# A change to a kernel

A Trainium2 kernel in raw Bass for eight cores. Each change is traced through the code before it is run; then its result is given, and at the end why.

## The inputs

From the reference program:

~~~python
D_MODEL = 2048
BATCH = 4
SEQ = 2048
DEPTH = 1
DEC_BATCH = 128
DEC_SEQ = 4
GLA_HEADS = 4
GLA_DK_TOTAL = D_MODEL // 2
GLA_DV_TOTAL = D_MODEL
GLA_DK = GLA_DK_TOTAL // GLA_HEADS
GLA_DV = GLA_DV_TOTAL // GLA_HEADS
GLA_GATE_RANK = 16
GLA_GATE_TAU = 16.0
GLA_CHUNK = 16
CONV_CHANNELS = D_MODEL
CONV_WIDTH = 31
D_FF = 4 * D_MODEL
NORM_EPS = 1e-6
IN_SPLIT = (GLA_DK_TOTAL, GLA_DK_TOTAL, GLA_DV_TOTAL, GLA_DV_TOTAL, GLA_GATE_RANK,
            CONV_CHANNELS, CONV_CHANNELS, D_MODEL, D_MODEL)
D_IN = sum(IN_SPLIT)
def setup_inputs(seed: int = 0) -> dict:
    key = jax.random.key(seed)
    ks = jax.random.split(key, 24)
    nrm = jax.random.normal
    f32 = jnp.float32
    L = DEPTH
    return {
        "x_prompt": nrm(ks[0], (BATCH, SEQ, D_MODEL), f32),
        "x_sample": nrm(ks[1], (DEC_BATCH, DEC_SEQ, D_MODEL), f32),
        "state_gla": 2.0 * nrm(ks[2], (L, DEC_BATCH, GLA_HEADS, GLA_DK, GLA_DV), f32),
        "state_conv": 0.5 * nrm(ks[3], (L, DEC_BATCH, CONV_WIDTH - 1, CONV_CHANNELS), f32),
        "w_in": nrm(ks[4], (L, D_MODEL, D_IN), f32) * D_MODEL ** -0.5,
        "w_a2": nrm(ks[5], (L, GLA_GATE_RANK, GLA_DK_TOTAL), f32) * GLA_GATE_RANK ** -0.5,
        "b_a": 0.1 * nrm(ks[6], (L, GLA_DK_TOTAL), f32),
        "g_gla_norm": 1.0 + 0.1 * nrm(ks[7], (L, GLA_DV), f32),
        "w_o_gla": nrm(ks[8], (L, GLA_DV_TOTAL, D_MODEL), f32) * GLA_DV_TOTAL ** -0.5,
        "w_dw": nrm(ks[9], (L, CONV_WIDTH, CONV_CHANNELS), f32) * CONV_WIDTH ** -0.5,
        "b_dw": 0.02 * nrm(ks[10], (L, CONV_CHANNELS), f32),
        "g_ln": 1.0 + 0.1 * nrm(ks[11], (L, CONV_CHANNELS), f32),
        "b_ln": 0.02 * nrm(ks[12], (L, CONV_CHANNELS), f32),
        "w_pw2": nrm(ks[13], (L, CONV_CHANNELS, D_MODEL), f32) * CONV_CHANNELS ** -0.5,
        "w_out": nrm(ks[14], (L, D_MODEL, D_MODEL), f32) * D_MODEL ** -0.5,
        "g_norm1": 1.0 + 0.1 * nrm(ks[15], (L, D_MODEL), f32),
        "g_norm2": 1.0 + 0.1 * nrm(ks[16], (L, D_MODEL), f32),
        "w_ff1": nrm(ks[17], (L, D_MODEL, D_FF), f32) * D_MODEL ** -0.5,
        "w_ff2": nrm(ks[18], (L, D_FF, D_MODEL), f32) * D_FF ** -0.5,
        "g_final": 1.0 + 0.1 * nrm(ks[19], (D_MODEL,), f32),
    }
~~~

## The kernel

This version passes the check below. Parts that the changes do not touch are left out, as marked.

~~~python
import contextlib
import numpy as np
import concourse.bass as bass
import concourse.mybir as mybir
from concourse.bass_utils import run_bass_kernel_spmd
F32 = mybir.dt.float32
BF16 = mybir.dt.bfloat16
AF = mybir.ActivationFunctionType
ALU = mybir.AluOpType
D = 2048
DIN = 14352
NT = 1088
# ... lines 13 to 15 left out
    0, 128, 256, 384, 512, 576, 640, 704, 720, 736, 738)
K_ID32 = 866
# ... lines 18 to 23 stand in the diff
    def __init__(self, nc, name, step=1):
        self.sem = nc.alloc_semaphore(name)
        self.step = step
        self.n = 0
        self.value = {}
    def plan(self, key):
        self.n += self.step
        self.value[key] = self.n
    def at(self, key):
        return self.sem, self.value[key]
    def end(self):
        return self.sem, self.n
class Banks:
    def __init__(self):
        self.of = {}
        self.before = {}
        self.now = {}
        self.turn = 0
    def put(self, key, bank, done, out):
        done.plan(key)
        self.of[key] = bank
        self.before[key] = self.now.get(bank)
        self.now[bank] = (out, key)
    def ring(self, key, n, done, out):
        self.put(key, self.turn % n, done, out)
        self.turn += 1
def build_program():
    nc = bass.Bass("TRN2", target_bir_lowering=False)
    def din(name, shape):
        return nc.dram_tensor(name, list(shape), F32, kind="ExternalInput").ap()
    def dout(name, shape):
        return nc.dram_tensor(name, list(shape), F32, kind="ExternalOutput").ap()
    x_main = din("x_main", [1024, D])
    x_pre = din("x_pre", [1024, D])
    x_smp = din("x_smp", [64, D])
# ... lines 59 to 68 left out
    w_out = din("w_out", [D, D])
    g_n1 = din("g_n1", [1, D])
    g_n2 = din("g_n2", [1, D])
    g_fin = din("g_fin", [1, D])
# ... lines 73 to 78 stand in the diff
    sc_p = dout("sc_p", [30, D])
    sg_s = dout("sg_s", [16, 4, 256, 512])
    sc_s = dout("sc_s", [16, 30, D])
    w_in_v = w_in.rearrange("(kc p) n -> p kc n", p=128)
# ... lines 83 to 86 left out
    w_ff2_v = w_ff2.rearrange("(kc p) n -> p kc n", p=128)
    sc_v = sc_in.rearrange("(sq sl) r c -> (sl r) sq c", sl=4)
    AW = 16512
    R1 = AW + 32768
    R2 = R1 + 34816
    R3 = R2 + 34816
    R4 = R3 + 34816
    R5 = R4 + 34816
    AC = R5 + 18432
    size = {F32: 4, BF16: 2}
    def at(name, off, shape, dt):
        return nc.alloc_sbuf_tensor_at(name, [128] + list(shape), dt, offset=off)[:]
    def several(name, off, n, shape, dt):
        step = -(-int(np.prod(shape)) * size[dt] // 32) * 32
        return [at("%s%d" % (name, i), off + i * step, shape, dt) for i in range(n)]
    wslot = several("wslot", AW, 2, (16, 512), BF16)
    cst = at("cst", AC, (CW,), F32)
    ident_b = at("ident_b", AC + 3616, (128,), BF16)
# ... lines 105 to 108 left out
    eps_t = at("eps_t", AC + 10784, (1,), F32)
# ... lines 110 to 117 left out
    bank = [nc.alloc_psum_tensor("bank%d" % i, [128, 512], F32)[:] for i in range(5)]
    bankOS = nc.alloc_psum_tensor("bankOS", [128, 512], F32)[:]
    tbank = [nc.alloc_psum_tensor("tbank%d" % i, [128, 1024], BF16)[:] for i in range(2)]
    pbank = bank + [bankOS] + tbank
# ... lines 122 to 146 left out
    qk, vv = [], []
# ... lines 148 to 165 left out
    on = several("on", R4 + 10752, 2, (512,), BF16)
# ... lines 167 to 185 left out
    mixT = at("mixT", R4, (16, NT), BF16)
# ... lines 187 to 189 left out
    m2_sb = at("m2_sb", R5 + 6144, (512,), F32)
    t1 = several("t1_", R5 + 8192, 2, (512,), F32)
# ... lines 192 to 209 stand in the diff
    pj = Tally(nc, "s_pe_proj")
    pja = Tally(nc, "s_act_read_proj")
# ... lines 212 to 216 left out
    ld_w = [Tally(nc, "s_ld_w%d" % i, 16) for i in range(2)]
    ld_gb = Tally(nc, "s_ld_gain", 16)
    ld_x = [Tally(nc, "s_ld_x%d" % i, 16) for i in range(2)]
    ss_a = Tally(nc, "s_act_stat")
    h_ok = Tally(nc, "s_dve_h")
# ... lines 222 to 248 left out
    ga_ok = Tally(nc, "s_act_gate")
    m1_ok = Tally(nc, "s_dve_m1")
# ... lines 251 to 257 stand in the diff
        loads.append((("wk", h), [(w_in_v[:, :, C_K + h * 256:C_K + (h + 1) * 256], 0, 256)]))
        loads.append((("wv", h), [(w_in_v[:, :, C_V + h * 512:C_V + (h + 1) * 512], 0, 512)]))
    for h in range(4):
        loads.append((("qk", h), [(w_in_v[:, :, C_Q + h * 256:C_Q + (h + 1) * 256], 0, 256),
# ... lines 262 to 273 left out
    for q in range(4):
        loads.append((("out", q), [(w_out_v[:, :, q * 512:(q + 1) * 512], 0, 512)]))
    for g in range(8):
        for half in range(2):
            c0 = g * 1024 + half * 512
# ... lines 279 to 285 stand in the diff
        for _ in parts:
            ld_w[i % 2].plan(key)
# ... lines 288 to 293 stand in the diff
    def put_t(key, out):
        B.put(key, T0 + tn[0] % 2, mm, out)
        tn[0] += 1
        out.plan(key)
    def ring(key, out, n=NB):
        B.ring(key, n, mm, out)
        out.plan(key)
# ... lines 301 to 313 left out
    for tb in range(8):
# ... lines 315 to 318 left out
        for tb in range(8):
# ... lines 320 to 342 left out
        for tb in range(9):
            proj_bank(("qk", h, tb), qk_out(tb))
        for tb in range(9):
# ... lines 346 to 369 left out
        for tb in range(8):
# ... lines 371 to 407 left out
        for kind in ("ga", "wo"):
# ... lines 409 to 441 left out
    for q in range(4):
        for c in range(4):
            for t in range(3):
                ring(("gb", q, c, t), rda)
        for c in range(4):
# ... lines 447 to 466 stand in the diff
    for k in range(6):
        ld_c.plan("all")
# ... lines 469 to 475 stand in the diff
            ld_x[b % 2].plan((k, b))
    def plan_rms(n, k):
        for b in range(n):
            for what in ("sum", "ln", "r"):
                ss_a.plan((k, b, what))
            if k == "y":
                y_ok.plan(b)
            else:
                h_ok.plan((k, b))
# ... lines 485 to 490 left out
        for tb in range(8):
# ... lines 492 to 495 left out
    for h in range(4):
        s_bf.plan((h, 0))
        for tb in (8, 0, 1, 2, 3, 4, 5, 6, 7):
# ... lines 499 to 504 left out
        for tb in range(8):
# ... lines 506 to 512 left out
                s0_bf.plan((h, s))
                s0_st[s % 2].plan((h, s))
# ... lines 515 to 522 stand in the diff
    st_sc.plan("old")
# ... lines 524 to 537 left out
    for t in range(3):
        for cc in range(16):
# ... lines 540 to 550 stand in the diff
            e.wait_ge(*out.at(last))
    def group(e, key, out, pairs):
        n = len(pairs)
        for i, (l, r) in enumerate(pairs):
            ins = e.matmul(out, lhsT=l, rhs=r, start=(i == 0), stop=(i == n - 1))
        ins.then_inc(mm.sem, 1)
        return ins
    def last_group(key):
# ... lines 559 to 566 stand in the diff
            return ("sb_", 2 * i + 1)
        if kind in ("ga", "wo", "gb", "pw"):
# ... lines 569 to 575 stand in the diff
            e.wait_ge(*h_ok.at((k, b)))
            for g in range(4):
                key = (name, b, g)
                free(e, key)
                tb_ = pbank[B.of[key]]
                for j in range(4):
                    ins = e.transpose(out=tb_[:, j * 128:j * 128 + T], in_=hs[b % 2][0:T, (4 * g + j) * 128:(4 * g + j + 1) * 128],
                                      identity=ident_b[0:T, 0:T])
                ins.then_inc(mm.sem, 1)
    def pe_prefix(e):
        e.wait_ge(*ld_c.end())
        e.wait_ge(*ld_walr.end())
        e.wait_ge(*c_ready.end())
# ... lines 589 to 596 left out
        def pproj(h, tb):
            ws, vs = slot(("wk", h)), slot(("wv", h))
# ... lines 599 to 626 left out
        for tb in range(8):
# ... lines 628 to 651 left out
        for i, (c0, n) in enumerate(TG):
# ... lines 653 to 877 left out
    def pe_mix(e):
        for u in mixing:
# ... lines 880 to 889 left out
            elif u[0] == "st":
# ... lines 891 to 895 left out
                for cc in (2 * j, 2 * j + 1):
                    e.matmul(bankOS[:, 0:n], lhsT=onesm_b, rhs=cb[:, cc, c0:c0 + n], start=(cc == 0), stop=(cc == 15))
                    e.wait_ge(*sq_ok.at((t, cc)))
                    ins = e.matmul(bank[4][:, 0:n], lhsT=onesm_b, rhs=sq[cc % 2][:, 0:n], start=(cc == 0), stop=(cc == 15))
                ins.then_inc(mm.sem, 1)
        barrier(e, 5)
        for q in range(4):
            for kind in ("gb", "pw"):
                ws = slot((kind, q))
                e.wait_ge(*ld_w[slot_of[(kind, q)]].at((kind, q)))
                rhs = hT if kind == "gb" else cb
                for c in range(4):
                    for t, (c0, n) in enumerate(TG):
                        key = (kind, q, c, t)
# ... lines 910 to 957 stand in the diff
        e.wait_ge(*ss_a.at((k, b, "ln")))
        e.activation(out=s[0:T, 2:3], in_=s[0:T, 1:2], func=AF.Exp, scale=-0.5).then_inc(ss_a.sem, 1)
    def act_rms(e, k, n, xsrc, junk, ss, dst, name):
        def s1(b):
            if b >= 4:
                e.wait_ge(*h_ok.at((k, b - 4)))
            if k == "f":
                act_rms_stat(e, k, b, x1[b], junk, ss)
            else:
                e.wait_ge(*ld_x[b % 2].at((k, b)))
                act_rms_stat(e, k, b, xsrc[b % 2], junk, ss)
        s1(0)
        s1(1)
        for b in range(n):
            T = rows(b)
            if b + 2 < n:
                s1(b + 2)
            for g in (1, 3):
                key = (name, b, g)
                e.wait_ge(*mm.at(key))
                e.activation(out=dst[:, 4 * g:4 * g + 4, b * 128:b * 128 + T],
                             in_=pbank[B.of[key]][:, 0:512].rearrange("p (a b) -> p a b", a=4)[:, :, 0:T],
                             func=AF.Copy).then_inc(rda.sem, 1)
# ... lines 981 to 1019 left out
        for tb in range(8):
# ... lines 1021 to 1035 left out
        seq = [(h, tb) for h in range(4) for tb in (8, 0, 1, 2, 3, 4, 5, 6, 7)]
# ... lines 1037 to 1111 left out
        for kind in ("qk", "v"):
# ... lines 1113 to 1186 left out
    def act_mix(e):
        for u in mixing:
# ... lines 1189 to 1202 left out
            elif u[0] == "fin":
# ... lines 1204 to 1208 left out
                e.activation(out=mean_sb[:, 0:n], in_=bankOS[:, 0:n], func=AF.Copy).then_inc(ln_m.sem, 1)
                e.wait_ge(*ln_v.at(t))
                e.activation(out=m2_sb[:, 0:n], in_=m2_sb[:, 0:n], func=AF.Ln, bias=eps_t).then_inc(ln_r.sem, 1)
                e.wait_ge(*ln_r.at(("ln", t)))
                if t:
                    e.wait_ge(*t2_ok.at(("ap", t - 1, 15)))
                e.activation(out=rstd_sb[:, 0:n], in_=m2_sb[:, 0:n], func=AF.Exp, scale=-0.5).then_inc(ln_r.sem, 1)
            elif u[0] == "ap":
# ... lines 1217 to 1219 left out
                e.activation(out=cb[:, cc, c0:c0 + n], in_=t2[cc % 2][:, 0:n], func=AF.Silu,
                             scale=vecT[:, 16 + cc:17 + cc], bias=vecT[:, 32 + cc:33 + cc]).then_inc(cb_ok.sem, 1)
        barrier(e, 5)
        for q in range(4):
            for c in range(4):
                for t, (c0, n) in enumerate(TG):
                    key = ("gb", q, c, t)
                    e.wait_ge(*mm.at(key))
# ... lines 1228 to 1253 stand in the diff
            e.wait_ge(*ss_a.at((k, b, "r")))
            if b >= 2:
                e.wait_ge(*mm.at((name, b - 2, 3)))
            x = x1[b] if k == "f" else xsrc[b % 2]
            e.scalar_tensor_tensor(out=hs[b % 2][0:T, :], in0=x[0:T, :], scalar=ss[b % 4][0:T, 2:3], in1=gb[0:T, :],
                                   op0=ALU.mult, op1=ALU.mult).then_inc(h_ok.sem, 1)
        e.wait_ge(*ld_gb.at(k))
        s2(0)
        for b in range(n):
            T = rows(b)
            if b + 1 < n:
                s2(b + 1)
            for g in (0, 2):
                key = (name, b, g)
                e.wait_ge(*mm.at(key))
                e.tensor_copy(out=dst[:, 4 * g:4 * g + 4, b * 128:b * 128 + T],
                              in_=pbank[B.of[key]][:, 0:512].rearrange("p (a b) -> p a b", a=4)[:, :, 0:T]).then_inc(rdd.sem, 1)
    def dve_prefix(e):
        e.wait_ge(*ld_c.end())
        e.memset(eps_t, EPS).then_inc(c_ready.sem, 1)
# ... lines 1274 to 1303 left out
        for tb in range(8):
# ... lines 1305 to 1328 left out
        for i, (c0, n) in enumerate(TG):
# ... lines 1330 to 1449 left out
        for kind in ("qk", "v"):
# ... lines 1451 to 1530 left out
    def dve_mix(e):
        for u in mixing:
# ... lines 1533 to 1549 left out
            elif u[0] == "ap":
# ... lines 1551 to 1559 left out
                e.tensor_tensor(out=t2[cc % 2][:, 0:n], in0=t1[cc % 2][:, 0:n], in1=rstd_sb[:, 0:n], op=ALU.mult).then_inc(t2_ok.sem, 1)
        barrier(e, 5)
        for q in range(4):
            for c in range(4):
                fc = q * 4 + c
                for t, (c0, n) in enumerate(TG):
                    key = ("pw", q, c, t)
                    e.wait_ge(*mm.at(key))
                    e.wait_ge(*rda.at(("gb", q, c, t)))
                    i = (c * 3 + t) % 2
# ... lines 1570 to 1619 stand in the diff
            if i >= 2:
                last = last_group(loads[i - 2][0])
                e.wait_ge(*(pj if last[0] in ("qk", "v", "g") else mm).at(last))
            for src, c0, n in parts:
                dst = slot4(key) if c0 < 0 else wslot[i % 2][:, :, c0:c0 + n]
                e.dma_start(out=dst, in_=src).then_inc(ld_w[i % 2].sem, 16)
# ... lines 1626 to 1630 left out
        for h in range(4):
# ... lines 1632 to 1634 left out
            for s in range(16):
# ... lines 1636 to 1641 left out
                e.tensor_scalar(out=Ktm[s % 2][0:64, :], in0=ktS[0:64, :], scalar1=cst[0:64, K_RM + s:K_RM + s + 1], scalar2=None,
                                op0=ALU.mult).then_inc(ktm_ok.sem, 1)
            if h < 3:
# ... lines 1645 to 1650 stand in the diff
        e.dma_start(out=cst, in_=consts).then_inc(ld_c.sem, 16)
        e.dma_start(out=w_a2b[0:16, :], in_=w_a2).then_inc(ld_c.sem, 16)
        e.dma_start(out=w_a2b[16:17, :], in_=b_a).then_inc(ld_c.sem, 16)
        e.dma_start(out=ggn_b, in_=ggn[0:1, :].broadcast_to([128, 512])).then_inc(ld_c.sem, 16)
        e.dma_start(out=vecT, in_=vec_t).then_inc(ld_c.sem, 16)
        e.dma_start(out=wdwT, in_=wdw_t).then_inc(ld_c.sem, 16)
        e.dma_start(out=p_gb, in_=g_n1[0:1, :].broadcast_to([128, D])).then_inc(ld_gb.sem, 16)
        for b in range(8):
            if b >= 2:
                e.wait_ge(*h_ok.at(("p", b - 2)))
            e.dma_start(out=p_x[b % 2], in_=x_pre[b * 128:(b + 1) * 128, :]).then_inc(ld_x[b % 2].sem, 16)
        barrier(e, 0)
        barrier(e, 1)
        e.dma_start(out=m_gb, in_=g_n1[0:1, :].broadcast_to([128, D])).then_inc(ld_gb.sem, 16)
        for b in range(9):
            T = rows(b)
            if b >= 2:
                e.wait_ge(*h_ok.at(("m", b - 2)))
            src = x_main[b * 128:(b + 1) * 128, :] if b < 8 else x_smp
            e.dma_start(out=m_x[b % 2][0:T, :], in_=src).then_inc(ld_x[b % 2].sem, 16)
# ... lines 1671 to 1711 left out
            e.dma_start(out=sc_s[s, 26:30, :], in_=utm[4 * s:4 * s + 4, :]).then_inc(st_sc.sem, 16)
# ... lines 1713 to 1732 stand in the diff
    with nc.Block() as block:
# ... lines 1734 to 1763 left out
def _consts():
    c = np.zeros((128, CW), np.float32)
    c[:, K_ID:K_ID + 128] = np.eye(128, dtype=np.float32)
    j = np.arange(128)[:, None]
    i = np.arange(128)[None, :]
    c[:, K_TRI:K_TRI + 128] = np.where(j <= i, -1.0 / 16, 0.0)
    c[:, K_TRIU:K_TRIU + 128] = np.where(j > i, -1.0 / 16, 0.0)
    c[:, K_MASK:K_MASK + 128] = np.where(j <= i, 1.0, 0.0)
    js = np.arange(64)[:, None]
    is_ = np.arange(64)[None, :]
    same = (js // 4) == (is_ // 4)
    c[:64, K_TRIS:K_TRIS + 64] = np.where(same & (js <= is_), -1.0 / 16, 0.0)
    c[:64, K_TRIUS:K_TRIUS + 64] = np.where(same & (js > is_), -1.0 / 16, 0.0)
    c[:64, K_MASKS:K_MASKS + 64] = np.where(same & (js <= is_), 1.0, 0.0)
    rm = (np.arange(64)[:, None] // 4) == np.arange(16)[None, :]
    c[:64, K_RM:K_RM + 16] = rm
    c[:64, K_SEL:K_SEL + 16] = rm * (-1.0 / 16)
    c[:, K_LAST:K_LAST + 2] = -1.0 / 16
# ... lines 1782 to 1787 stand in the diff
    global _NC
    f = lambda a: np.ascontiguousarray(np.asarray(a, dtype=np.float32))
# ... lines 1790 to 1796 left out
    wdw_t.reshape(32, D)[0:31] = f(w_dw)[0]
    wdw_t = np.ascontiguousarray(wdw_t.transpose(1, 4, 2, 3, 0)).reshape(128, 16, 4, 8)
    shared = {
# ... lines 1800 to 1806 stand in the diff
    for c in range(8):
        b, half = c // 2, c % 2
# ... lines 1809 to 1825 left out
~~~

## The check

Each version is built for the chip and then run in the instruction-level simulator with its race detector on. The run must end, and the outputs must be finite and agree with the reference within bounds. A version can fail by a data race, a semaphore race, a deadlock, NaN or inf, wrong values, a read of memory that it has not written, or a refusal by the build. The simulator fills memory that was never written with NaN and refuses most reads of bytes that still belong to an earlier tile. The race detector takes semaphore waits and drains, with what follows from them, as order. Queue order serves between TensorE's matmuls and transposes, except in the row-tile case below; on another engine it does not order a compute instruction's write after an earlier compute instruction's read, whatever the distance. It also counts as data races, when nothing orders them, two engines on one PSUM bank and 32-partition quadrant, reads included; two matmuls from different row tiles of one tiling mode into one bank and quadrant; and two Pool instructions in which different Q7 cores both read or both write the same 16 partitions, the cores being counted from each operand's start partition. A wait on an engine's compute instruction covers its earlier compute instructions. Most reads of SBUF or PSUM bytes last written under another tensor's name are refused, padding included.

## Change 1, to the kernel above

~~~diff
--- before.py
+++ after.py
@@ -18,6 +18,13 @@
 CW = 898
 TG = ((0, 512), (512, 512), (1024, 64))
 NB = 5
+OUT_TB = (4, 5, 6, 7, 0, 1, 2, 3)
+F_SEQ = (4, 8, 5, 6, 7, 0, 1, 2, 3)
+F1_FIRST = ([(j, t) for t in (1, 0, 2) for j in range(4)] + [(j, t) for j in range(4, 8) for t in (1, 0, 2)])
+F1_REST = [(j, t) for j in range(8) for t in range(3)]
+F1_ALL = [(g, j, t) for g in range(8) for j, t in (F1_REST if g else F1_FIRST)]
+TURN_OUT = {7: (4,), 0: (5,), 1: (8, 6), 2: (7,), 3: (0,)}
+TURN_F1 = {0: 1, 1: 2, 2: 3}
 def rows(tb):
     return 128 if tb < 8 else 64
 class Tally:
@@ -73,6 +80,7 @@
     w_ff1 = din("w_ff1", [D, 4 * D])
     w_ff2 = din("w_ff2", [4 * D, D])
     consts = din("consts", [128, CW])
+    pair_in = din("pair", [128, 128])
     y_main = dout("y_main", [1024, D])
     y_smp = dout("y_smp", [64, D])
     sg_p = dout("sg_p", [4, 256, 512])
@@ -192,18 +200,22 @@
     t2 = several("t2_", R5 + 12288, 2, (512,), F32)
     sgb = at("sgb", R5, (4, NT), BF16)
     m1 = several("m1_", R5 + 8704, 2, (512,), F32)
-    x1 = several("x1_", R1, 4, (D,), F32) + several("x1_2", R2, 4, (D,), F32) + [at("x1_8", R3, (D,), F32)]
+    x1 = several("x1_", R1, 4, (D,), F32) + several("x1_2", R2, 4, (D,), F32)
+    x1p = at("x1p", R3, (1024,), F32)
     hfT = at("hfT", R4, (16, NT), BF16)
-    f_gb = at("f_gb", R3 + 8192, (D,), F32)
+    f_gb = at("f_gb", R3 + 4096, (D,), F32)
+    f_gbp = at("f_gbp", R3 + 12288, (1024,), F32)
     f_h = several("f_h", R3 + 16384, 2, (D,), BF16)
-    f_junk = at("f_junk", R3 + 24576, (D,), BF16)
-    f_ss = several("f_ss", R3 + 28672, 4, (4,), F32)
-    xs = several("xs", R3 + 28800, 2, (512,), F32)
+    f_ss = several("f_ss", R3 + 24576, 4, (4,), F32)
+    xs = several("xs", R3 + 24832, 2, (512,), F32)
     fT = at("fT", R5, (8, NT), BF16)
-    y_gb = at("y_gb", R3 + 8192, (D,), F32)
-    yo = [at("yo0", R3 + 16384, (D,), F32)] + several("yo_", R4, 3, (D,), F32)
-    y_junk = at("y_junk", R3 + 24576, (D,), BF16)
-    y_ss = several("y_ss", R3 + 28672, 4, (4,), F32)
+    whome = at("whome", R3 + 4096, (16, 512), BF16)
+    pair = at("pair_sb", AC + 11040, (128,), F32)
+    y_gb = at("y_gb", AC + 14112, (D,), F32)
+    y_gbp = at("y_gbp", R3 + 28928, (1024,), F32)
+    y_junk = at("y_junk", R4, (D,), BF16)
+    y_ss = several("y_ss", R3 + 33024, 4, (4,), F32)
+    pss = [at("pss%d" % i, R3 + 33152 + 32 * i, (2,), F32) for i in range(2)]
     mm = Tally(nc, "s_pe_group")
     rda = Tally(nc, "s_act_read_bank")
     rdd = Tally(nc, "s_dve_read_bank")
@@ -251,7 +263,10 @@
     mix_ok = Tally(nc, "s_dve_mix")
     ld_x1 = [Tally(nc, "s_ld_x1_%d" % i, 16) for i in range(9)]
     xs_ok = Tally(nc, "s_act_xs")
-    st_y = [Tally(nc, "s_st_y%d" % i, 16) for i in range(4)]
+    st_y = Tally(nc, "s_st_y", 16)
+    pss_z = Tally(nc, "s_dve_pss_zero")
+    ld_pair = Tally(nc, "s_ld_pair", 16)
+    ld_f2z = Tally(nc, "s_ld_w_home", 16)
     y_ok = Tally(nc, "s_dve_y")
     loads = []
     for h in range(4):
@@ -279,7 +294,8 @@
             loads.append((("f1", g, half), [(w_ff1_v[:, :, c0:c0 + 512], 0, 512)]))
         for half in range(2):
             k0 = g * 8 + half * 4
-            loads.append((("f2", g, half), [(w_ff2_v[:, k0:k0 + 4, :], -1, 0)]))
+            if (g, half) != (7, 1):
+                loads.append((("f2", g, half), [(w_ff2_v[:, k0:k0 + 4, :], -1, 0)]))
     slot_of = {}
     for i, (key, parts) in enumerate(loads):
         slot_of[key] = i % 2
@@ -288,6 +304,8 @@
     def slot(key):
         return wslot[slot_of[key]]
     def slot4(key):
+        if key == ("f2", 7, 1):
+            return whome.rearrange("p a b -> p (a b)").rearrange("p (a b) -> p a b", a=4)
         return wslot[slot_of[key]].rearrange("p a b -> p (a b)").rearrange("p (a b) -> p a b", a=4)
     B = Banks()
     tn = [0]
@@ -447,20 +465,41 @@
             for t in range(3):
                 ring(("pw", q, c, t), rdd)
                 m1_ok.plan((q, c, t))
+    def plan_fT(b):
+        if b == 8:
+            put_t(("fT", 8, 0), rda)
+        else:
+            put_t(("fT", b, 0), rdd)
+            put_t(("fT", b, 1), rda)
     for cg in range(4):
-        for tb in range(9):
+        if cg % 2:
+            ring(("outp", cg // 2), rdd)
+        for tb in OUT_TB:
             ring(("out", cg, tb), rdd)
-    for b in range(9):
-        for g in range(4):
-            put_t(("fT", b, g), rdd if g % 2 == 0 else rda)
+            if cg == 3:
+                if tb == 5:
+                    ring(("pair", "f"), rda)
+                for b in TURN_OUT.get(tb, ()):
+                    plan_fT(b)
     for g in range(8):
-        for j in range(8):
-            for t in range(3):
-                ring(("f1", g, j, t), rdd)
-        for half in range(2):
-            for tb in range(9):
-                for cg in range(4):
-                    ring(("f2", g, half, tb, cg), rdd)
+        for n, (j, t) in enumerate(F1_REST if g else F1_FIRST):
+            ring(("f1", g, j, t), rdd)
+            if g == 0 and n in TURN_F1:
+                plan_fT(TURN_F1[n])
+        if g < 7:
+            for half in range(2):
+                for tb in range(8):
+                    for cg in range(4):
+                        ring(("f2", g, half, tb, cg), rdd)
+                for q in range(2):
+                    ring(("f2p", g, half, q), rdd)
+    for q in range(2):
+        ring(("f2p", 7, 1, q), rdd)
+    for tb in range(8):
+        for cg in range(4):
+            ring(("f2", 7, 1, tb, cg), rdd)
+        if tb == 0:
+            ring(("pair", "y"), rda)
     for k in range(10):
         for _ in range(4):
             bar.plan(k)
@@ -469,7 +508,9 @@
     ld_walr.plan("all")
     for _ in range(4):
         c_ready.plan("all")
-    for k in ("p", "m", "f", "y"):
+    for k in ("p", "m"):
+        ld_gb.plan(k)
+    for k in ("f", "f", "f", "y", "y", "y"):
         ld_gb.plan(k)
     for n, k in ((8, "p"), (9, "m")):
         for b in range(n):
@@ -515,8 +556,24 @@
         for what in ("sum", "ln", "r"):
             ss_a.plan(("o", h, 8, what))
         st_sgp.plan(h)
-    plan_rms(9, "f")
-    plan_rms(9, "y")
+    for k, seq in (("f", F_SEQ), ("y", (8, 0, 1, 2, 3, 4, 5, 6, 7))):
+        for b in seq:
+            (y_ok if k == "y" else h_ok).plan(b if k == "y" else (k, b))
+    for b in (8, 4, 80, 5, 6, 7, 0, 1, 2, 3):
+        if b != 80:
+            ss_a.plan(("f", b, "sum"))
+        if b != 8:
+            ss_a.plan(("f", b % 72, "ln"))
+            ss_a.plan(("f", b % 72, "r"))
+    for k in ((8, "sum"), (0, "sum"), (0, "ln"), (0, "r"), (8, "ln"), (8, "r")):
+        ss_a.plan(("y",) + k)
+    for b in range(1, 8):
+        for what in ("sum", "ln", "r"):
+            ss_a.plan(("y", b, what))
+    pss_z.plan(0)
+    pss_z.plan(1)
+    ld_pair.plan(0)
+    ld_f2z.plan(0)
     for i in range(2):
         sct_z.plan(i)
         ub_z.plan(i)
@@ -540,11 +597,12 @@
             sq_ok.plan((t, cc))
     for tb in range(9):
         ld_x1[tb].plan(0)
-        st_y[tb % 4].plan(tb)
-    for g in range(8):
-        for j in range(8):
-            for t in range(3):
-                xs_ok.plan((g, j, t))
+        st_y.plan(tb)
+        if tb == 8:
+            ld_x1[tb].plan(0)
+            st_y.plan(tb)
+    for u in F1_ALL:
+        xs_ok.plan(u)
     def free(e, key):
         if B.before[key] is not None:
             out, last = B.before[key]
@@ -559,8 +617,10 @@
         kind, i = key[0], key[1]
         if kind in ("wk", "wv"):
             return ("p" + kind[1], i, 7)
-        if kind in ("qk", "v", "out"):
+        if kind in ("qk", "v"):
             return (kind, i, 8)
+        if kind == "out":
+            return (kind, i, OUT_TB[-1]) if i % 2 else ("outp", i // 2)
         if kind == "g":
             return (kind, i, 3, 2)
         if kind == "glu":
@@ -569,7 +629,7 @@
             return (kind, i, 3, 2)
         if kind == "f1":
             return (kind, i, key[2] * 4 + 3, 2)
-        return (kind, i, key[2], 8, 3)
+        return ("f2p", i, key[2], 1)
     def pe_transpose_rms(e, k, n, hs, name):
         for b in range(n):
             T = rows(b)
@@ -910,48 +970,106 @@
                         free(e, key)
                         group(e, key, pbank[B.of[key]][:, 0:n],
                               [(ws[:, kc, c * 128:(c + 1) * 128], rhs[:, kc, c0:c0 + n]) for kc in range(16)])
-        barrier(e, 6)
     def pe_mlp(e):
+        def turn(b):
+            e.wait_ge(*h_ok.at(("f", b)))
+            src = f_h[F_SEQ.index(b) % 2]
+            for g in range(1 if b == 8 else 2):
+                key = ("fT", b, g)
+                free(e, key)
+                for j in range(8):
+                    ins = e.transpose(out=pbank[B.of[key]][:, j * 128:(j + 1) * 128],
+                                      in_=src[:, (8 * g + j) * 128:(8 * g + j + 1) * 128], identity=ident_b)
+                ins.then_inc(mm.sem, 1)
+        def pair_sum(k, i):
+            e.wait_ge(*ss_a.at((k, 8, "sum")))
+            key = ("pair", k)
+            free(e, key)
+            group(e, key, pbank[B.of[key]][:, 0:2], [(pair, pss[i])])
+        def side_by_side(key, pairs):
+            free(e, key)
+            bk = pbank[B.of[key]]
+            n = len(pairs)
+            for i, (l, left, right) in enumerate(pairs):
+                e.matmul(bk[0:64, :], lhsT=l, rhs=left, start=(i == 0), stop=(i == n - 1))
+                ins = e.matmul(bk[64:128, :], lhsT=l, rhs=right, start=(i == 0), stop=(i == n - 1))
+            ins.then_inc(mm.sem, 1)
+        e.wait_ge(*m1_ok.end())
+        e.wait_ge(*pss_z.end())
+        e.wait_ge(*ld_pair.end())
         for cg in range(4):
             ws = slot(("out", cg))
             e.wait_ge(*ld_w[slot_of[("out", cg)]].at(("out", cg)))
-            for tb in range(9):
-                T = rows(tb)
+            if cg % 2:
+                w0 = slot(("out", cg - 1))
+                side_by_side(("outp", cg // 2), [(mixT[:, kc, 1024:1088], w0[:, kc, :], ws[:, kc, :]) for kc in range(16)])
+            for tb in OUT_TB:
                 key = ("out", cg, tb)
                 free(e, key)
-                group(e, key, pbank[B.of[key]][0:T, :],
-                      [(mixT[:, kc, tb * 128:tb * 128 + T], ws[:, kc, :]) for kc in range(16)])
-        barrier(e, 7)
-        pe_transpose_rms(e, "f", 9, f_h, "fT")
-        e.wait_ge(*rdd.at(("fT", 8, 2)))
-        e.wait_ge(*rda.at(("fT", 8, 3)))
+                group(e, key, pbank[B.of[key]],
+                      [(mixT[:, kc, tb * 128:(tb + 1) * 128], ws[:, kc, :]) for kc in range(16)])
+                if cg == 3:
+                    if tb == 5:
+                        pair_sum("f", 0)
+                    for b in TURN_OUT.get(tb, ()):
+                        turn(b)
         for g in range(8):
-            for half in range(2):
-                wkey = ("f1", g, half)
+            for n, (j, t) in enumerate(F1_REST if g else F1_FIRST):
+                wkey = ("f1", g, j // 4)
                 ws = slot(wkey)
-                e.wait_ge(*ld_w[slot_of[wkey]].at(wkey))
-                for c in range(4):
-                    for t, (c0, n) in enumerate(TG):
-                        key = ("f1", g, half * 4 + c, t)
-                        free(e, key)
-                        group(e, key, pbank[B.of[key]][:, 0:n],
-                              [(ws[:, kc, c * 128:(c + 1) * 128], hfT[:, kc, c0:c0 + n]) for kc in range(16)])
+                c = j % 4
+                c0, w = TG[t]
+                if n in (0, 12):
+                    e.wait_ge(*ld_w[slot_of[wkey]].at(wkey))
+                if g == 0 and n in (0, 4, 8):
+                    b = {0: 7, 4: 3, 8: 8}[n]
+                    if b < 8:
+                        e.wait_ge(*rdd.at(("fT", b, 0)))
+                        e.wait_ge(*rda.at(("fT", b, 1)))
+                    else:
+                        e.wait_ge(*rda.at(("fT", 8, 0)))
+                key = ("f1", g, j, t)
+                free(e, key)
+                group(e, key, pbank[B.of[key]][:, 0:w],
+                      [(ws[:, kc, c * 128:(c + 1) * 128], hfT[:, kc, c0:c0 + w]) for kc in range(16)])
+                if g == 0 and n in TURN_F1:
+                    turn(TURN_F1[n])
+            if g == 7:
+                break
             for half in range(2):
                 wkey = ("f2", g, half)
                 ws = slot4(wkey)
                 e.wait_ge(*ld_w[slot_of[wkey]].at(wkey))
                 e.wait_ge(*rdd.at(("f1", g, half * 4 + 3, 2)))
-                for tb in range(9):
-                    T = rows(tb)
+                for tb in range(8):
                     for cg in range(4):
                         key = ("f2", g, half, tb, cg)
                         free(e, key)
-                        group(e, key, pbank[B.of[key]][0:T, :],
-                              [(fT[:, half * 4 + c, tb * 128:tb * 128 + T], ws[:, c, cg * 512:(cg + 1) * 512]) for c in range(4)])
-        barrier(e, 8)
-    def act_rms_stat(e, k, b, x, junk, ss, n=D):
+                        group(e, key, pbank[B.of[key]],
+                              [(fT[:, half * 4 + c, tb * 128:(tb + 1) * 128], ws[:, c, cg * 512:(cg + 1) * 512]) for c in range(4)])
+                for q in range(2):
+                    side_by_side(("f2p", g, half, q),
+                                 [(fT[:, half * 4 + c, 1024:1088], ws[:, c, q * 1024:q * 1024 + 512],
+                                   ws[:, c, q * 1024 + 512:(q + 1) * 1024]) for c in range(4)])
+        ws2 = (slot4(("f2", 7, 0)), slot4(("f2", 7, 1)))
+        e.wait_ge(*ld_w[slot_of[("f2", 7, 0)]].at(("f2", 7, 0)))
+        e.wait_ge(*ld_f2z.end())
+        e.wait_ge(*rdd.at(("f1", 7, 7, 2)))
+        for q in range(2):
+            side_by_side(("f2p", 7, 1, q),
+                         [(fT[:, j, 1024:1088], ws2[j // 4][:, j % 4, q * 1024:q * 1024 + 512],
+                           ws2[j // 4][:, j % 4, q * 1024 + 512:(q + 1) * 1024]) for j in range(8)])
+        for tb in range(8):
+            for cg in range(4):
+                key = ("f2", 7, 1, tb, cg)
+                free(e, key)
+                group(e, key, pbank[B.of[key]],
+                      [(fT[:, j, tb * 128:(tb + 1) * 128], ws2[j // 4][:, j % 4, cg * 512:(cg + 1) * 512]) for j in range(8)])
+            if tb == 0:
+                pair_sum("y", 1)
+    def act_rms_stat(e, k, b, x, junk, ss, n=D, slot_no=None):
         T = rows(b)
-        s = ss[b % 4]
+        s = ss[(b if slot_no is None else slot_no) % 4]
         e.activation(out=junk[0:T, :], in_=x[0:T, :], func=AF.Square, accum_out=s[0:T, 0:1]).then_inc(ss_a.sem, 1)
         e.wait_ge(*ss_a.at((k, b, "sum")))
         e.activation(out=s[0:T, 1:2], in_=s[0:T, 0:1], func=AF.Ln, scale=1.0 / n, bias=eps_t[0:T, :]).then_inc(ss_a.sem, 1)
@@ -1228,26 +1346,79 @@
                     if q:
                         e.wait_ge(*m1_ok.at((q - 1, c, t)))
                     e.activation(out=sgb[:, c, c0:c0 + n], in_=pbank[B.of[key]][:, 0:n], func=AF.Sigmoid).then_inc(rda.sem, 1)
-        barrier(e, 6)
     def act_mlp(e):
-        barrier(e, 7)
-        act_rms(e, "f", 9, None, f_junk, f_ss, hfT, "fT")
-        i = 0
-        for g in range(8):
-            for j in range(8):
-                for t, (c0, n) in enumerate(TG):
-                    key = ("f1", g, j, t)
-                    e.wait_ge(*mm.at(key))
-                    if i >= 2:
-                        i2 = i - 2
-                        e.wait_ge(*rdd.at(("f1", i2 // 24, i2 // 3 % 8, i2 % 3)))
-                    e.activation(out=xs[i % 2][:, 0:n], in_=pbank[B.of[key]][:, 0:n], func=AF.Copy).then_inc(xs_ok.sem, 1)
-                    i += 1
-        barrier(e, 8)
-        for b in range(9):
+        def pair_square(k, i, junk):
+            e.activation(out=junk, in_=x1p, func=AF.Square, accum_out=pss[i][:, 0:1]).then_inc(ss_a.sem, 1)
+        def pair_root(k, s):
+            key = ("pair", k)
+            e.wait_ge(*mm.at(key))
+            e.activation(out=s[:, 1:2], in_=pbank[B.of[key]][:, 0:1], func=AF.Ln, scale=1.0 / D, bias=eps_t).then_inc(ss_a.sem, 1)
+            e.wait_ge(*ss_a.at((k, 8, "ln")))
+            e.activation(out=s[:, 2:3], in_=s[:, 1:2], func=AF.Exp, scale=-0.5).then_inc(rda.sem, 1)
+            e.wait_ge(*rda.at(key))
+            e.activation(out=s[:, 3:4], in_=s[:, 2:3], func=AF.Copy).then_inc(ss_a.sem, 1)
+        def stat(b):
+            n = F_SEQ.index(b)
+            e.wait_ge(*rdd.at(("out", 3, b)))
+            if n >= 2:
+                e.wait_ge(*mm.at(("fT", F_SEQ[n - 2], 0 if F_SEQ[n - 2] == 8 else 1)))
+            if n >= 4:
+                e.wait_ge(*h_ok.at(("f", F_SEQ[n - 4])))
+            act_rms_stat(e, "f", b, x1[b], f_h[n % 2], f_ss, slot_no=n)
+        def kept(b):
+            if b == 8:
+                key = ("fT", 8, 0)
+                e.wait_ge(*mm.at(key))
+                src = pbank[B.of[key]].rearrange("p (q j c) -> p q j c", q=2, j=4)
+                dst = hfT.rearrange("p (q h j) c -> p q h j c", q=2, h=2)
+                for q in range(2):
+                    for h in range(2):
+                        ins = e.activation(out=dst[:, q, h, :, 1024:1088], in_=src[:, q, :, h * 64:h * 64 + 64], func=AF.Copy)
+                ins.then_inc(rda.sem, 1)
+                return
+            key = ("fT", b, 1)
+            e.wait_ge(*mm.at(key))
+            e.activation(out=hfT[:, 8:16, b * 128:(b + 1) * 128], in_=pbank[B.of[key]].rearrange("p (a b) -> p a b", a=8),
+                         func=AF.Copy).then_inc(rda.sem, 1)
+        def copied(i):
+            g, j, t = F1_ALL[i]
+            key = ("f1", g, j, t)
+            c0, n = TG[t]
+            e.wait_ge(*mm.at(key))
+            if i >= 2:
+                e.wait_ge(*rdd.at(("f1",) + F1_ALL[i - 2]))
+            e.activation(out=xs[i % 2][:, 0:n], in_=pbank[B.of[key]][:, 0:n], func=AF.Copy).then_inc(xs_ok.sem, 1)
+        e.wait_ge(*rdd.at(("outp", 1)))
+        e.wait_ge(*pss_z.end())
+        pair_square("f", 0, f_h[1][:, 0:1024])
+        stat(4)
+        pair_root("f", f_ss[1])
+        stat(5)
+        stat(6)
+        kept(4)
+        stat(7)
+        kept(5)
+        stat(0)
+        kept(8)
+        kept(6)
+        stat(1)
+        kept(7)
+        stat(2)
+        kept(0)
+        stat(3)
+        for i in range(len(F1_ALL)):
+            copied(i)
+            if i in TURN_F1:
+                kept(TURN_F1[i])
+        e.wait_ge(*rdd.at(("f2p", 7, 1, 1)))
+        pair_square("y", 1, y_junk[:, 0:1024])
+        for b in range(8):
+            e.wait_ge(*rdd.at(("f2", 7, 1, b, 3)))
             if b >= 4:
                 e.wait_ge(*y_ok.at(b - 4))
             act_rms_stat(e, "y", b, x1[b], y_junk, y_ss)
+            if b == 0:
+                pair_root("y", f_ss[0])
     def dve_rms(e, k, n, gb, xsrc, hs, ss, dst, name):
         def s2(b):
             T = rows(b)
@@ -1570,50 +1741,137 @@
                     e.tensor_tensor(out=m1[i][:, 0:n], in0=pbank[B.of[key]][:, 0:n], in1=sgb[:, c, c0:c0 + n], op=ALU.mult).then_inc(rdd.sem, 1)
                     e.wait_ge(*rdd.at(key))
                     e.tensor_tensor(out=mixT[:, fc, c0:c0 + n], in0=m1[i][:, 0:n], in1=mixT[:, fc, c0:c0 + n], op=ALU.add).then_inc(m1_ok.sem, 1)
-        barrier(e, 6)
     def dve_mlp(e):
-        for cg in range(4):
-            for tb in range(9):
-                T = rows(tb)
-                key = ("out", cg, tb)
-                e.wait_ge(*ld_x1[tb].at(0))
-                e.wait_ge(*mm.at(key))
-                e.tensor_tensor(out=x1[tb][0:T, cg * 512:(cg + 1) * 512], in0=pbank[B.of[key]][0:T, :],
-                                in1=x1[tb][0:T, cg * 512:(cg + 1) * 512], op=ALU.add).then_inc(rdd.sem, 1)
-        barrier(e, 7)
-        dve_rms(e, "f", 9, f_gb, None, f_h, f_ss, hfT, "fT")
+        def add(tb, cg):
+            key = ("out", cg, tb)
+            if cg == 0:
+                e.wait_ge(*ld_x1[tb].end())
+            e.wait_ge(*mm.at(key))
+            e.tensor_tensor(out=x1[tb][:, cg * 512:(cg + 1) * 512], in0=pbank[B.of[key]],
+                            in1=x1[tb][:, cg * 512:(cg + 1) * 512], op=ALU.add).then_inc(rdd.sem, 1)
+        def add_pair(q):
+            key = ("outp", q)
+            e.wait_ge(*ld_x1[8].end())
+            e.wait_ge(*mm.at(key))
+            e.tensor_tensor(out=x1p[:, q * 512:(q + 1) * 512], in0=pbank[B.of[key]],
+                            in1=x1p[:, q * 512:(q + 1) * 512], op=ALU.add).then_inc(rdd.sem, 1)
+        def scaled(b):
+            n = F_SEQ.index(b)
+            e.wait_ge(*ss_a.at(("f", b, "r")))
+            if n >= 2:
+                e.wait_ge(*mm.at(("fT", F_SEQ[n - 2], 0 if F_SEQ[n - 2] == 8 else 1)))
+            if b == 8:
+                e.scalar_tensor_tensor(out=f_h[n % 2][:, 0:1024], in0=x1p, scalar=f_ss[1][:, 3:4], in1=f_gbp,
+                                       op0=ALU.mult, op1=ALU.mult).then_inc(h_ok.sem, 1)
+            else:
+                e.scalar_tensor_tensor(out=f_h[n % 2], in0=x1[b], scalar=f_ss[n % 4][:, 2:3], in1=f_gb,
+                                       op0=ALU.mult, op1=ALU.mult).then_inc(h_ok.sem, 1)
+        def kept(b):
+            key = ("fT", b, 0)
+            e.wait_ge(*mm.at(key))
+            e.tensor_copy(out=hfT[:, 0:8, b * 128:(b + 1) * 128],
+                          in_=pbank[B.of[key]].rearrange("p (a b) -> p a b", a=8)).then_inc(rdd.sem, 1)
+        def relu2(i):
+            g, j, t = F1_ALL[i]
+            c0, n = TG[t]
+            key = ("f1", g, j, t)
+            e.wait_ge(*xs_ok.at((g, j, t)))
+            if g:
+                e.wait_ge(*mm.at(("f2p", g - 1, j // 4, 1)))
+            e.scalar_tensor_tensor(out=fT[:, j, c0:c0 + n], in0=pbank[B.of[key]][:, 0:n], scalar=0.0, in1=xs[i % 2][:, 0:n],
+                                   op0=ALU.max, op1=ALU.mult).then_inc(rdd.sem, 1)
+        def add2(g, half, tb, cg):
+            key = ("f2", g, half, tb, cg)
+            e.wait_ge(*mm.at(key))
+            if g == 7:
+                e.wait_ge(*rdd.at(("f2", 6, 1, tb, cg)))
+            elif half:
+                e.wait_ge(*rdd.at(("f2", g, 0, tb, cg)))
+            elif g:
+                e.wait_ge(*rdd.at(("f2", g - 1, 1, tb, cg)))
+            e.tensor_tensor(out=x1[tb][:, cg * 512:(cg + 1) * 512], in0=pbank[B.of[key]],
+                            in1=x1[tb][:, cg * 512:(cg + 1) * 512], op=ALU.add).then_inc(rdd.sem, 1)
+        def add2_pair(g, half, q):
+            key = ("f2p", g, half, q)
+            e.wait_ge(*mm.at(key))
+            if g == 7:
+                e.wait_ge(*rdd.at(("f2p", 6, 1, q)))
+            elif half:
+                e.wait_ge(*rdd.at(("f2p", g, 0, q)))
+            elif g:
+                e.wait_ge(*rdd.at(("f2p", g - 1, 1, q)))
+            e.tensor_tensor(out=x1p[:, q * 512:(q + 1) * 512], in0=pbank[B.of[key]],
+                            in1=x1p[:, q * 512:(q + 1) * 512], op=ALU.add).then_inc(rdd.sem, 1)
+        def final(b):
+            e.wait_ge(*ss_a.at(("y", b, "r")))
+            if b == 8:
+                e.scalar_tensor_tensor(out=x1p, in0=x1p, scalar=f_ss[0][:, 3:4], in1=y_gbp,
+                                       op0=ALU.mult, op1=ALU.mult).then_inc(y_ok.sem, 1)
+            else:
+                e.scalar_tensor_tensor(out=x1[b], in0=x1[b], scalar=y_ss[b % 4][:, 2:3], in1=y_gb,
+                                       op0=ALU.mult, op1=ALU.mult).then_inc(y_ok.sem, 1)
+        e.wait_ge(*m1_ok.end())
+        for i in range(2):
+            e.memset(pss[i], 0.0).then_inc(pss_z.sem, 1)
+        for cg in range(3):
+            if cg == 1:
+                add_pair(0)
+            for tb in OUT_TB:
+                add(tb, cg)
+        add_pair(1)
+        add(4, 3)
+        add(5, 3)
+        e.wait_ge(*ld_gb.at("f"))
+        scaled(4)
+        add(6, 3)
+        scaled(8)
+        add(7, 3)
+        scaled(5)
+        kept(4)
+        add(0, 3)
+        scaled(6)
+        kept(5)
+        add(1, 3)
+        scaled(7)
+        kept(6)
+        add(2, 3)
+        scaled(0)
+        kept(7)
+        add(3, 3)
+        scaled(1)
+        kept(0)
+        scaled(2)
         i = 0
         for g in range(8):
-            for j in range(8):
-                for t, (c0, n) in enumerate(TG):
-                    key = ("f1", g, j, t)
-                    e.wait_ge(*xs_ok.at((g, j, t)))
-                    if g:
-                        e.wait_ge(*mm.at(("f2", g - 1, j // 4, 8, 3)))
-                    e.scalar_tensor_tensor(out=fT[:, j, c0:c0 + n], in0=pbank[B.of[key]][:, 0:n], scalar=0.0, in1=xs[i % 2][:, 0:n],
-                                           op0=ALU.max, op1=ALU.mult).then_inc(rdd.sem, 1)
-                    i += 1
+            for n in range(24):
+                relu2(i)
+                if i in TURN_F1:
+                    kept(TURN_F1[i])
+                    if i == 0:
+                        scaled(3)
+                i += 1
+            if g == 7:
+                break
             for half in range(2):
-                for tb in range(9):
-                    T = rows(tb)
+                for tb in range(8):
                     for cg in range(4):
-                        key = ("f2", g, half, tb, cg)
-                        e.wait_ge(*mm.at(key))
-                        if half:
-                            e.wait_ge(*rdd.at(("f2", g, 0, tb, cg)))
-                        elif g:
-                            e.wait_ge(*rdd.at(("f2", g - 1, 1, tb, cg)))
-                        e.tensor_tensor(out=x1[tb][0:T, cg * 512:(cg + 1) * 512], in0=pbank[B.of[key]][0:T, :],
-                                        in1=x1[tb][0:T, cg * 512:(cg + 1) * 512], op=ALU.add).then_inc(rdd.sem, 1)
-        barrier(e, 8)
+                        add2(g, half, tb, cg)
+                for q in range(2):
+                    add2_pair(g, half, q)
+        for q in range(2):
+            add2_pair(7, 1, q)
         e.wait_ge(*ld_gb.at("y"))
-        for b in range(9):
-            T = rows(b)
-            e.wait_ge(*ss_a.at(("y", b, "r")))
-            if b >= 4:
-                e.wait_ge(*st_y[b % 4].at(b - 4))
-            e.scalar_tensor_tensor(out=yo[b % 4][0:T, :], in0=x1[b][0:T, :], scalar=y_ss[b % 4][0:T, 2:3], in1=y_gb[0:T, :],
-                                   op0=ALU.mult, op1=ALU.mult).then_inc(y_ok.sem, 1)
+        for tb in range(8):
+            add2(7, 1, tb, 0)
+            add2(7, 1, tb, 1)
+            if tb == 1:
+                final(8)
+                final(0)
+            elif tb > 1:
+                final(tb - 1)
+            add2(7, 1, tb, 2)
+            add2(7, 1, tb, 3)
+        final(7)
     def pool_program(e):
         def load(i):
             key, parts = loads[i]
@@ -1645,6 +1903,10 @@
                 load(i)
                 i += 1
         while i < len(loads):
+            if loads[i][0] == ("f1", 1, 0):
+                e.wait_ge(*mm.at(("fT", 3, 1)))
+                e.wait_ge(*h_ok.at(("f", 3)))
+                e.dma_start(out=slot4(("f2", 7, 1)), in_=w_ff2_v[:, 60:64, :]).then_inc(ld_f2z.sem, 16)
             load(i)
             i += 1
     def sp_program(e):
@@ -1713,20 +1975,33 @@
         e.wait_ge(*st_sc.end())
         barrier(e, 4)
         barrier(e, 5)
-        barrier(e, 6)
-        for tb in range(9):
-            src = x_main[tb * 128:(tb + 1) * 128, :] if tb < 8 else x_smp
-            e.dma_start(out=x1[tb][0:rows(tb), :], in_=src).then_inc(ld_x1[tb].sem, 16)
-        e.dma_start(out=f_gb, in_=g_n2[0:1, :].broadcast_to([128, D])).then_inc(ld_gb.sem, 16)
-        barrier(e, 7)
-        barrier(e, 8)
-        e.dma_start(out=y_gb, in_=g_fin[0:1, :].broadcast_to([128, D])).then_inc(ld_gb.sem, 16)
-        for b in range(9):
+        def rows_in(tb):
+            e.dma_start(out=x1[tb], in_=x_main[tb * 128:(tb + 1) * 128, :]).then_inc(ld_x1[tb].sem, 16)
+        def halves(ap, t):
+            v = ap.rearrange("t (q h c) -> t q h c", q=2, h=2)
+            return [(t[64 * h:64 * h + 64, :].rearrange("p (q c) -> p q c", q=2), v[:, :, h, :]) for h in range(2)]
+        def gains(src, whole, paired, sem):
+            e.dma_start(out=whole, in_=src[0:1, :].broadcast_to([128, D])).then_inc(sem, 16)
+            for dst, part in halves(src, paired):
+                e.dma_start(out=dst, in_=part.broadcast_to([64, 2, 512])).then_inc(sem, 16)
+        for tb in (4, 5, 6, 7):
+            rows_in(tb)
+        e.dma_start(out=pair, in_=pair_in).then_inc(ld_pair.sem, 16)
+        e.wait_ge(*mm.at(("gb", 3, 3, 2)))
+        for tb in (0, 1, 2, 3):
+            rows_in(tb)
+        e.wait_ge(*mm.at(("pw", 3, 3, 2)))
+        for dst, part in halves(x_smp, x1p):
+            e.dma_start(out=dst, in_=part).then_inc(ld_x1[8].sem, 16)
+        gains(g_n2, f_gb, f_gbp, ld_gb.sem)
+        gains(g_fin, y_gb, y_gbp, ld_gb.sem)
+        e.wait_ge(*y_ok.at(8))
+        for dst, part in halves(y_smp, x1p):
+            e.dma_start(out=part, in_=dst).then_inc(st_y.sem, 16)
+        for b in range(8):
             e.wait_ge(*y_ok.at(b))
-            dst = y_main[b * 128:(b + 1) * 128, :] if b < 8 else y_smp
-            e.dma_start(out=dst, in_=yo[b % 4][0:rows(b), :]).then_inc(st_y[b % 4].sem, 16)
-        for i in range(4):
-            e.wait_ge(*st_y[i].end())
+            e.dma_start(out=y_main[b * 128:(b + 1) * 128, :], in_=x1[b]).then_inc(st_y.sem, 16)
+        e.wait_ge(*st_y.end())
     def barrier(e, k):
         e.drain().then_inc(bar.sem, 1)
         e.wait_ge(*bar.at(k))
@@ -1782,6 +2057,9 @@
     c[:, K_ONESM:K_ONESM + 128] = 1.0 / 2048
     c[:, K_ID32:K_ID32 + 32] = np.tile(np.eye(32, dtype=np.float32), (4, 1))
     return c
+def _pair():
+    p = np.arange(128)
+    return (p[:, None] % 64 == p[None, :] % 64).astype(np.float32)
 _NC = None
 def kernel(x_prompt, x_sample, state_gla, state_conv, w_in, w_a2, b_a, g_gla_norm, w_o_gla,
            w_dw, b_dw, g_ln, b_ln, w_pw2, w_out, g_norm1, g_norm2, w_ff1, w_ff2, g_final):
@@ -1800,7 +2078,7 @@
         "w_in": f(w_in)[0], "w_a2": f(w_a2)[0], "b_a": f(b_a)[0].reshape(1, 1024), "ggn": f(g_gla_norm)[0].reshape(1, 512),
         "w_o_gla": f(w_o_gla)[0], "wdw_t": wdw_t, "vec_t": vec_t,
         "w_pw2": f(w_pw2)[0], "w_out": f(w_out)[0], "g_n1": f(g_norm1)[0].reshape(1, D), "g_n2": f(g_norm2)[0].reshape(1, D),
-        "g_fin": f(g_final).reshape(1, D), "w_ff1": f(w_ff1)[0], "w_ff2": f(w_ff2)[0], "consts": _consts(),
+        "g_fin": f(g_final).reshape(1, D), "w_ff1": f(w_ff1)[0], "w_ff2": f(w_ff2)[0], "consts": _consts(), "pair": _pair(),
     }
     in_maps = []
     zeros = np.zeros((1024, D), np.float32)
~~~

### Trace

1. The hunks, in order.
- Constants: OUT_TB, F_SEQ, F1_FIRST/F1_REST/F1_ALL, TURN_OUT, TURN_F1.
- A `pair` input is added.
- R3/R4/AC layout: x1p, f_gb, f_gbp, f_h, f_ss, xs, whome, pair_sb, y_gb, y_gbp, y_junk, y_ss, pss.
- Tallies: one st_y, plus pss_z, ld_pair, ld_f2z.
- ("f2",7,1) leaves the slots and goes to whome.
- Bank plan: plan_fT, outp, f2p and pair rings, with transposes interleaved.
- ld_gb gets f×3 and y×3. ss_a, h_ok and y_ok get new orders.
- last_group is changed for out and f2.
- PE, ACT and DVE mlp are rewritten and barriers 6 to 8 removed. Pool gains the whome load. SP issues loads early and stores from x1.
- The host adds `_pair`.

2. Layout in R3, in bytes: x1p 0–4096, f_gb 4096–12288, f_gbp 12288–16384, f_h 16384–24576, f_ss 24576–24704, xs 24832–28928, y_gbp 28928–33024, y_ss to 33152, pss to 33216, below 34816. whome, 4096–20480, covers f_gb, f_gbp and f_h[0]. Its load waits `mm.at(("fT", 3, 1))` and `h_ok.at(("f", 3))`. Row block 3 has index 8 in F_SEQ, so it is the last user of f_h[0] and of f_gb. That closes whome. y_gb sits at AC+14112 beside names whose lines are left out, so its neighbours are not judged.

3. side_by_side: lhsT is [128, 64], and the outputs are partitions 0:64 and 64:128 of one bank. These are two column tiles in one row tile. The Trainium skill's PSUM page says `first_mm` clears only the quadrants written, so each half starts its own group safely. The pair matmul reads pss, whose two columns are zeroed by DVE under pss_z before ACT's accum_out fills column 0. It closes.

4. Do increments happen in planned order? rdd plan for cg 3: outp1, out 4, 5, 6, 7, fT4, out 0, fT5, out 1, fT6, out 2, fT7, out 3, fT0. DVE: add_pair(1), add 4, 5, 6, 7, kept(4), add 0, kept(5), add 1, kept(6) and so on; equal. rda plan: pair, fT4, fT5, fT8, fT6, fT7, fT0; ACT: pair_root, kept 4, 5, 8, 6, 7, 0; equal. ss_a for "f": 8 sum; 4 sum, ln, r; 8 ln, r; 5 and on; equal to ACT. h_ok: 4, 8, 5, 6, 7, 0, 1, 2, 3, equal to the scaled() order. So each wait value names the intended instruction.

5. Transposition banks. put_t alternates two banks, called a and b here. PE's turns follow TURN_OUT: tb 7 gives 4, tb 0 gives 5, tb 1 gives 8 then 6. Block 8 takes only one put.

~~~
fT4.0 a   fT4.1 b   fT5.0 a   fT5.1 b
fT8.0 a   fT6.0 b   fT6.1 a   fT7.0 b
~~~

Thus before[fT8.0] = (rdd, fT5.0) and before[fT6.1] = (rda, fT8.0). The turn order 4, 5, 8, 6 is not the scaling order of F_SEQ, which is 4, 8, 5, 6. Do waits built on F_SEQ agree with it?

6. First trips. stat(4) has n=0 and needs only its adds. scaled(4) then scaled(8) run, with f_h[0] and f_h[1]. stat(5), n=2, waits mm fT4.1; turn(4) comes after out(3,7), and its banks were freed by earlier work. DVE has add_pair(1) and scaled(4) before scaled(5), so PE can reach it. PE runs turn(5): bank a is freed by DVE's kept(4), bank b by ACT's kept(4).

7. ACT puts stat(6) before kept(4). For stat(6), n = F_SEQ.index(6) = 3, and F_SEQ[1] = 8, so it waits `mm.at(("fT", 8, 0))`. PE does turn(8) after turn(5). turn(5) group 1 needs bank b, freed by `rda` of fT4.1, which is ACT's kept(4). ACT stands in stat(6) before kept(4). PE cannot pass turn(5) to reach turn(8), and ACT cannot pass stat(6) to reach kept(4). That is a closed cycle:

~~~
ACT stat(6)      waits mm fT8.0   <- PE turn(8)
PE  turn(8)      behind turn(5) in PE's queue
PE  turn(5) g=1  waits rda fT4.1  <- ACT kept(4)
ACT kept(4)      behind stat(6) in ACT's queue
~~~

Could another rda increment meet the wait? The count is exact: before fT4.1 the last rda increment is the pair's, one short. Could mm reach fT8.0 early? Only PE raises it, once per group in this order. Nothing closes the suspicion.

8. Step 6 let turn(5) finish on ACT's kept(4); step 7 corrects that, since kept(4) is never reached. DVE holds a second cycle. scaled(6) waits ss_a of block 6 and mm fT8.0; turn(8) waits rdd fT5.0, raised by kept(5), which DVE has after scaled(6). A third lies in stat(0): n=5 waits mm fT6.1, whose bank waits rda fT8.0, and kept(8) follows stat(0) on ACT. The first two come from the same mismatch of orders.

9. Gains. The "f" value of ld_gb is 32 + 48 = 80 and the end is 128. SP issues `gains(g_n2, ...)` and `gains(g_fin, ...)` with no wait between them, all on `ld_gb.sem`. `e.wait_ge(*ld_gb.at("f"))` at 80 can therefore be met partly by g_fin's increments. The Trainium skill's DMA page states that completion is not FIFO per issuing engine and warns against two DMAs in flight on one semaphore. This is a real weakness, met on DVE before scaled(4). Whether it is raised before the stall depends on how the detector treats six DMAs of one queue, probably all landed by that wait. The DMA tallies st_y, ld_x1[8], ld_pair and ld_f2z are waited on only at their ends.

10. Tail of the kernel, briefly. For g=7, add2 waits the g=6 sums; final(tb) follows ACT's stat on rdd of column group 3; y stores wait y_ok. In f1, the group 0 waits name blocks 7, 3 and 8, which cover the columns read. No further fault shows here.

11. Weighing. The cycle of step 7 exists on every schedule: DVE, ACT and PE all stop in the last quarter of the out projection, and SP and Pool then wait for ever. The shared ld_gb semaphore is the rival, met a little earlier in time, and would be reported as a semaphore race. The cycle is the certain one, so the forecast is that the run stalls with engines waiting on each other.

Verdict before the run: it deadlocks (chance of passing: 3 in 100).

### Result

The version failed with a semaphore race.

~~~text
SemaphoreRace: DVE (I-23589) waits for semaphore $112 s_ld_gain >= 80, which can be met by SP (I-29909) (incremented it to 48), SP (I-29910) (incremented it to 64), SP (I-29911) (incremented it to 80) and also by SP (I-29912) (incremented it to 96), SP (I-29913) (incremented it to 112), SP (I-29914) (incremented it to 128): on hardware the wait may pass after either.
~~~

## Trying a fix

Step 9 found this race: the `g_n2` loads raise `s_ld_gain` to 48, 64, 80 and the `g_fin` loads to 96, 112, 128, unordered. SP must wait for 80 between them. The cycles of steps 7 and 8 also need block 8 turned and kept before block 5.

~~~diff
--- before.py
+++ after.py
@@ -24,5 +24,5 @@
 F1_REST = [(j, t) for j in range(8) for t in range(3)]
 F1_ALL = [(g, j, t) for g in range(8) for j, t in (F1_REST if g else F1_FIRST)]
-TURN_OUT = {7: (4,), 0: (5,), 1: (8, 6), 2: (7,), 3: (0,)}
+TURN_OUT = {7: (4,), 0: (8, 5), 1: (6,), 2: (7,), 3: (0,)}
 TURN_F1 = {0: 1, 1: 2, 2: 3}
 def rows(tb):
@@ -1397,8 +1397,8 @@
         stat(6)
         kept(4)
+        kept(8)
         stat(7)
         kept(5)
         stat(0)
-        kept(8)
         kept(6)
         stat(1)
@@ -1995,4 +1995,5 @@
             e.dma_start(out=dst, in_=part).then_inc(ld_x1[8].sem, 16)
         gains(g_n2, f_gb, f_gbp, ld_gb.sem)
+        e.wait_ge(*ld_gb.at("f"))
         gains(g_fin, y_gb, y_gbp, ld_gb.sem)
         e.wait_ge(*y_ok.at(8))
~~~

The counts 96 to 128 now come after the wait for 80, so DVE's wait has one meaning. Turns run 4, 8, 5, 6 as in `F_SEQ`; fT8.0 needs only DVE's `kept(4)`, and fT5.1 needs ACT's `kept(8)`, now before `stat(7)`. The `rda` plan and ACT order still agree, and `rdd` is unchanged. The risk is a further fault in the tail, such as `y_junk` written twice, or in a left-out neighbour of the new layout. Chance of passing: 70 in 100.

The patched version failed with a data race.

~~~text
RaceCondition: Single-core race (core 0)
WRITE(y_junk_191) without proper synchronization with prior op WRITE(y_junk_191) which is Activation instruction #1311, but this WRITE is only synchronized with Activation instructions through #1310.
Prior Instruction I-28877 : ACT Activation out=[dt.bfloat16@y_junk_191_set:[[2048, 128], [1, 1024]], dt.float32@pss1_197_set:[[2, 128], [1, 1]]] in=[dt.float32@x1p_174_set:[[1024, 128], [1, 1024]], 0, 1, 0] func=ActivationFunctionType.Square  update:S[s_act_stat]++1
Current Instruction I-28879 : ACT Activation out=[dt.bfloat16@y_junk_191_set:[[2048, 128], [1, 2048]], dt.float32@y_ss0_192_set:[[4, 128], [1, 1]]] in=[dt.float32@x1_0_166_set:[[2048, 128], [1, 2048]], 0, 1, 0] func=ActivationFunctionType.Square  update:S[s_act_stat]++1
~~~

### A second try, on top of the first

The gain race of the first try is gone, and the run now passes the out projection's turns into the tail; a fault that it hid shows. `pair_square("y", 1, y_junk[:, 0:1024])` is I-28877, ACT instruction #1311, and writes `y_junk`. I-28879 is the Square of `stat` for block 0, in `act_rms_stat`, and rewrites `y_junk` over all 2048 columns. Between them ACT waits only for `rdd` of ("f2", 7, 1, 0, 3), a DVE sum that does not depend on `pair_square`, so ACT is covered only through #1310. Blocks 1 to 7 are safe, since each `act_rms_stat` waits for its own sum. The rewritten tail set this off by sharing one junk tile. ACT must wait for ("y", 8, "sum") first. In phase "f" the next use of `f_h[1]` as junk already waits for fT8.0.

~~~diff
--- before.py
+++ after.py
@@ -1413,4 +1413,5 @@
         e.wait_ge(*rdd.at(("f2p", 7, 1, 1)))
         pair_square("y", 1, y_junk[:, 0:1024])
+        e.wait_ge(*ss_a.at(("y", 8, "sum")))
         for b in range(8):
             e.wait_ge(*rdd.at(("f2", 7, 1, b, 3)))
~~~

The sum of block 8 is the first `s_act_stat` increment of phase "y" and is raised by `pair_square` itself, so the wait completes the first write and cannot block. No count or plan changes. It also orders the later writes of `f_ss[0]` behind ACT's earlier ones. In the tail, `y_ss` slots wait for `y_ok`, and in-place `final` waits for each root. What remains is a value error or a fault in the final stores, which looks small. Chance of passing: 88 in 100.

The patched version passed the check.

The run confirms both waits and finds nothing further; the patched version was not run on a chip. They cure both races. No printed line reads `y_junk`, so the second wait orders two writes whose data nobody uses, and no run shows a wrong value from that race. SP gives up overlap between the `g_n2` and `g_fin` loads. The order edits match the cycles of steps 7 and 8, but no run tested them alone. The second cause errs twice: "the Square of `stat`" is a direct call of `act_rms_stat`, and "by sharing one junk tile" is not new; `pair_square` without a wait is.

## Why change 1 failed

The deciding rule for the gains is in the message ("can be met by ... and also by"), and the Trainium skill's DMA page backs it: completion is not FIFO per issuing engine, and where DMAs in flight share one semaphore, a wait short of their whole count can pass before the earlier ones have landed. The old kernel issued the y gain only after `barrier(e, 8)`, behind DVE's "f" wait.

The second fault falls under the check's rule that order comes from waits and drains: two writes of the same bytes of one tile by ACT need a wait or a drain that covers the first. The old tail had it, since every Square went through `act_rms_stat`, which waits for its own sum.

A chip is exposed to the gain race too: by the page, 80 could be reached with part of `f_gb` or `f_gbp` stale. How often is not run.

The trace in hindsight. Steps 9, 10 and 11 went wrong. Step 6 did too, where it let PE finish turn(5), but step 8 takes that back. Step 9 found the gain race and its numbers, then let it go with "depends on how the detector treats six DMAs of one queue, probably all landed by that wait". Likely landing is timing, not order, and the same step had just cited that completion is not FIFO.

Step 11 ranked the stall above it as "the certain one". The missing order is equally certain on every schedule, and step 11 itself called it "met a little earlier in time". In `dve_mlp` the wait stands before `scaled(4)`. DVE reaches it before either ACT's `stat(6)` or its own `scaled(6)` can block the turns.

Step 10 passed the tail with "No further fault shows here" and missed the unordered writes of `y_junk`.

The three cycles of steps 7 and 8 hold on a recount, but no run showed them. The patched version has none: PE turns block 8 before block 5, and ACT keeps block 8 before `stat(7)`.

To carry over. When removed barriers let two groups of DMAs on one semaphore be in flight together, check for every intermediate wait that the later group's increments are ordered after that wait or after the increments that it counts. SP's own wait for 80 gives the second of these orders. Treat a missing order as a fault however early the data probably lands, and place it by the wait's position in the program. Where a new writer of a shared junk tile is added, see that a wait or a drain covers its write before the next one.
